# A change to a kernel

A Trainium2 kernel in raw Bass. Each change is traced through the code before it is run; then its result is given, and at the end why.

## The inputs

From the reference program:

~~~python
D_MODEL = 1024
BATCH = 1
SEQ = 2048
DEPTH = 1
CHUNK = 64
N_META = 16
LEAD_PAD = CHUNK - N_META
EPS = 1e-6
MIX_WIDTH = D_MODEL
M_HEADS = 4
M_WIDTH = MIX_WIDTH // 2
M_HEAD_DIM = M_WIDTH // M_HEADS
CONV_K = 4
G_HEADS = 4
G_WIDTH = MIX_WIDTH - M_WIDTH
G_V_DIM = G_WIDTH // G_HEADS
G_K_DIM = G_V_DIM // 2
G_K_WIDTH = G_HEADS * G_K_DIM
G_RANK = 16
G_TAU = 16.0
N_GROUPS = 4
EXPERTS_PER_GROUP = 8
N_EXPERTS = N_GROUPS * EXPERTS_PER_GROUP
TOP_K = 2
D_EXPERT = D_MODEL // 4
EXPERT_BLOCK = 128
IN_SPLITS = (2 * M_WIDTH, M_WIDTH, M_WIDTH, M_HEADS, M_HEADS, G_K_WIDTH, G_K_WIDTH, G_WIDTH, G_WIDTH, G_RANK)
IN_WIDTH = sum(IN_SPLITS)
F32 = jnp.float32
kernel_name = "hybrid_mlstm_gla_hiermoe"
_drawn_inputs = setup_inputs
def setup_inputs(seed: int = 0) -> dict:
    key = jax.random.key(seed)
    ks = jax.random.split(key, 24)
    nrm = lambda k, shape, scale: jax.random.normal(k, shape, F32) * scale
    gains = lambda k, shape: 1.0 + nrm(k, shape, 0.02)
    gate_b = jnp.stack([nrm(ks[6], (DEPTH, M_HEADS), 0.1),
                        jnp.linspace(3.0, 6.0, M_HEADS, dtype=F32) + nrm(ks[7], (DEPTH, M_HEADS), 0.1)], axis=1)
    return {
        "x": nrm(ks[0], (BATCH, SEQ, D_MODEL), 1.0),
        "meta_tokens": nrm(ks[1], (N_META, D_MODEL), 1.0),
        "norm1_g": gains(ks[2], (DEPTH, D_MODEL)),
        "w_in": nrm(ks[3], (DEPTH, D_MODEL, IN_WIDTH), D_MODEL ** -0.5),
        "conv_w": nrm(ks[4], (DEPTH, CONV_K, 2 * M_WIDTH), CONV_K ** -0.5),
        "conv_b": nrm(ks[5], (DEPTH, 2 * M_WIDTH), 0.02),
        "gate_b": gate_b,
        "m_norm_g": gains(ks[8], (DEPTH, M_WIDTH)),
        "a_w2": nrm(ks[9], (DEPTH, G_RANK, G_K_WIDTH), G_RANK ** -0.5),
        "a_b": nrm(ks[10], (DEPTH, G_K_WIDTH), 0.1),
        "g_norm_g": gains(ks[11], (DEPTH, G_WIDTH)),
        "w_out": nrm(ks[12], (DEPTH, MIX_WIDTH, D_MODEL), MIX_WIDTH ** -0.5),
        "norm2_g": gains(ks[13], (DEPTH, D_MODEL)),
        "wr_g": nrm(ks[14], (DEPTH, D_MODEL, N_GROUPS), D_MODEL ** -0.5),
        "br_g": nrm(ks[15], (DEPTH, N_GROUPS), 0.01),
        "wr_e": nrm(ks[16], (DEPTH, D_MODEL, N_EXPERTS), D_MODEL ** -0.5),
        "br_e": nrm(ks[17], (DEPTH, N_EXPERTS), 0.01),
        "w_gate": nrm(ks[18], (DEPTH, N_EXPERTS, D_MODEL, D_EXPERT), D_MODEL ** -0.5),
        "w_up": nrm(ks[19], (DEPTH, N_EXPERTS, D_MODEL, D_EXPERT), D_MODEL ** -0.5),
        "w_down": nrm(ks[20], (DEPTH, N_EXPERTS, D_EXPERT, D_MODEL), D_EXPERT ** -0.5),
        "final_norm_g": gains(ks[21], (D_MODEL,)),
    }
def setup_inputs(seed=0):
    import zlib
    import numpy as np
    out = dict(_drawn_inputs(seed))
    spreads = {}
    factors = {'conv_b': 4.298,
     'm_norm_g': 12.048,
     'g_norm_g': 9.703,
     'br_g': 64.0,
     'br_e': 19.248,
     'final_norm_g': 7.541,
     'norm2_g': 4.149}
    for name, (base, spread) in spreads.items():
        noise = np.random.default_rng([zlib.crc32(name.encode()), seed]).standard_normal(out[name].shape)
        drawn = base * np.exp(spread * noise) if base else spread * noise
        out[name] = __import__('jax').numpy.asarray(drawn.astype(out[name].dtype))
    for name, factor in factors.items():
        out[name] = (out[name] * factor).astype(out[name].dtype)
    return out
~~~

## The kernel

This version passes the check below. Parts that the changes do not touch are left out, as marked.

~~~python
import math
from contextlib import ExitStack
import concourse.bass as bass
from concourse import mybir
D_MODEL, SEQ, N_META = 1024, 2048, 16
EPS = 1e-6
M_HEADS, M_DIM, CONV_K = 4, 128, 4
G_HEADS, G_V, G_K, G_RANK, G_TAU = 4, 128, 64, 16, 16.0
M_WIDTH, G_WIDTH, G_KW = M_HEADS * M_DIM, G_HEADS * G_V, G_HEADS * G_K
N_GROUPS, PER_GROUP = 4, 8
N_EXPERTS = N_GROUPS * PER_GROUP
TOP_K, D_EXPERT = 2, 256
P = 128
KT = D_MODEL // P
CHUNKS = 1 + SEQ // P
PAD = P - N_META
TILES = SEQ // P
# ... lines 18 to 27 left out
MISC = 2 * M_HEADS + G_RANK
LN_QK = math.log(M_DIM ** -0.5 / 4)
# ... lines 30 to 38 stand in the diff
R_CONVB = R_CONVW + CONV_K * KT
R_AB = R_CONVB + KT
# ... lines 41 to 45 left out
I32 = mybir.dt.int32
# ... lines 47 to 50 left out
def wait(eng, sem, value):
    if not (isinstance(value, int) and value <= 0):
        eng.wait_ge(sem, value)
# ... lines 54 to 71 left out
def mixer_phase(nc, t, c_all):
    vec, ident, mhalf, eps_col = c_all["vec"], c_all["ident"], c_all["mhalf"], c_all["eps_col"]
    views = c_all["views"]
    ctx = ExitStack()
    with ctx:
        def sb(name, shape, dt=F32):
            return ctx.enter_context(nc.sbuf_tensor(name, shape, dt))
        def sem(name):
            return ctx.enter_context(nc.semaphore(name))
# ... lines 81 to 102 left out
        rows = {n: sb("row_" + n, [M_HEADS, P]) for n in
# ... lines 104 to 138 left out
        bank = [ctx.enter_context(nc.psum_tensor(f"bank{i}", [P, 512], F32)) for i in range(8)]
        w_loaded = [sem(f"w_loaded{i}") for i in range(8)]
        vec_loaded, small_loaded = sem("vec_loaded"), sem("small_loaded")
        vec_T, vec_ready = sem("vec_T"), sem("vec_ready")
        consts, consts_v, x_zeroed = sem("consts"), sem("consts_v"), sem("x_zeroed")
# ... lines 144 to 147 left out
        v_ready, v_out, o_ready, o_out = sem("v_ready"), sem("v_out"), sem("o_ready"), sem("o_out")
# ... lines 149 to 165 left out
        og_used, y_ready, yT_ready, yT_out, yT_stored = (sem("og_used"), sem("y_ready"), sem("yT_ready"),
                                                         sem("yT_out"), sem("yT_stored"))
# ... lines 168 to 173 stand in the diff
            mix(0, 0)
            with eng.Fori(0, N_LOOP) as j:
# ... lines 176 to 186 left out
        def _(sp):
# ... lines 188 to 190 left out
            for src, row in ((t["norm1_g"], R_NORM1), (t["conv_w"], R_CONVW), (t["conv_b"], R_CONVB),
                             (t["a_b"], R_AB), (t["m_norm_g"], R_MG), (t["g_norm_g"], R_GG)):
                count = src.shape[0] * src.shape[1] // P
# ... lines 194 to 224 left out
        def _(pool):
            n = [0]
            def link(ins):
                n[0] += 1
                ins.then_inc(pool_seq, 1)
                pool.wait_ge(pool_seq, n[0])
            pool.memset(x_in[:, :], 0.0).then_inc(x_zeroed, 1)
            link(pool.memset(ident[:, :], 0.0))
            link(pool.affine_select(out=ident[:, :], in_=ident[:, :], compare_op=ALU.not_equal, fill=1.0, base=0,
                                    pattern=[[-1, P]], channel_multiplier=1))
# ... lines 235 to 238 left out
            link(pool.affine_select(out=cmask[:, :], in_=cmask[:, :], compare_op=ALU.is_ge, fill=NEG, base=0,
                                    pattern=[[1, P]], channel_multiplier=-1))
            for i, half in enumerate(LEVELS):
# ... lines 242 to 245 left out
                link(pool.affine_select(out=lmask_f.rearrange("p (b r) -> p b r", r=size),
                                        in_=lmask_f.rearrange("p (b r) -> p b r", r=size), compare_op=ALU.is_ge,
                                        fill=0.0, base=0, pattern=[[-size, P // size], [0, size]], channel_multiplier=1))
                link(pool.affine_select(out=lmask_f.rearrange("p (b r) -> p b r", r=size),
                                        in_=lmask_f.rearrange("p (b r) -> p b r", r=size), compare_op=ALU.is_ge,
                                        fill=0.0, base=half - 1, pattern=[[size, P // size], [0, size]],
                                        channel_multiplier=-1))
# ... lines 253 to 257 left out
            def x_power(m):
                pool.wait_ge(x_ss, m + 1)
                pool.tensor_tensor(xms[:, :], xss[:, :], eps_col[:, :], ALU.add).then_inc(pool_seq, 1)
                n[0] += 1
                pool.wait_ge(pool_seq, n[0])
# ... lines 263 to 265 left out
            def mix(c, par):
# ... lines 267 to 270 left out
                pool.sem_clear(pool_seq)
                n[0] = 0
            pool.sem_clear(pool_seq)
            n[0] = 0
            def before_last():
                for k in range(KT):
                    at_k = slice(k * D_MODEL, (k + 1) * D_MODEL)
                    pool.wait_ge(w_out_hi, k + 1)
# ... lines 279 to 286 stand in the diff
            n = [0]
            def link(ins):
                n[0] += 1
                ins.then_inc(act_seq, 1)
                act.wait_ge(act_seq, n[0])
            def x_norm(m):
# ... lines 293 to 299 left out
                nc.scalar.activation(xn[:, :], x_in[:, :], ACT.Copy, scale=xrs[:, :]).then_inc(xn_ready, 1)
# ... lines 301 to 335 left out
            def mix(c, par):
# ... lines 337 to 363 left out
                nc.scalar.activation(cth[:, :, :], acc[:, :, :], ACT.Tanh, scale=0.5).then_inc(conv_tanh, 1)
# ... lines 365 to 377 left out
                if last:
                    for k in range(KT):
                        if k % (KT // 2) == 0:
                            act.wait_ge(w_out_loaded[k // (KT // 2)], 16)
                        w_k = views["w_raw"][:, k * D_MODEL:(k + 1) * D_MODEL]
# ... lines 383 to 390 stand in the diff
                        x_norm(c + 2)
                    out_v(c + 1, nxt)
                act.wait_ge(h_ready, c + 1)
                nc.scalar.activation(sq, y[:, 0:M_WIDTH], ACT.Square).then_inc(sqm_ready, 1)
# ... lines 395 to 594 left out
        def _(v):
            n = [0]
            def step(ins):
                n[0] += 1
                ins.then_inc(dve_seq, 1)
            def settle():
                v.wait_ge(dve_seq, n[0])
            def link(ins):
                step(ins)
                settle()
# ... lines 605 to 635 left out
            def mix(c, par):
# ... lines 637 to 660 left out
                for j in range(CONV_K):
                    for i in range(KT):
                        w = vec[:, R_CONVW + j * KT + i:R_CONVW + j * KT + i + 1]
                        src = conv_in[par][:, i, j:j + P]
# ... lines 665 to 768 left out
                for h in range(M_HEADS):
                    src = bank[4 - 2 * (h // 2)][:, (h % 2) * 256:(h % 2) * 256 + M_DIM + 1]
# ... lines 771 to 807 left out
                v.sem_clear(dve_seq)
                n[0] = 0
            settle()
            v.sem_clear(dve_seq)
            n[0] = 0
            chunk_program(v, mix)
def router_phase(nc, t, c, h_all, logits):
    ctx = ExitStack()
    with ctx:
        def sb(name, shape, dt=F32):
            return ctx.enter_context(nc.sbuf_tensor(name, shape, dt))
        def sem(name):
            return ctx.enter_context(nc.semaphore(name))
# ... lines 821 to 825 left out
        wr = sb("wr", [P, KT, N_GROUPS + N_EXPERTS])
# ... lines 827 to 832 stand in the diff
        r_loaded, g_loaded, zeroed, zeros_stored = sem("wr_loaded"), sem("g2_loaded"), sem("zeroed"), sem("zeros_stored")
        xn_free = [sem(f"xn2_free{p}") for p in range(2)]
        y_hi_out, y_lo_out = sem("y_hi_out"), sem("y_lo_out")
        o1_ready, o_ready, h1_ready, h_ready, h_kept = (sem("o1_ready"), sem("o2_ready"), sem("h1_ready"), sem("h2_ready"),
# ... lines 837 to 840 left out
        pool_seq = sem("pool_seq2")
# ... lines 842 to 851 left out
        def _(sp):
            sp.dma_start(g2[:, :], t["norm2_g"].partition_broadcast(P)).then_inc(g_loaded, 16)
            sp.dma_start(wr[:, :, 0:N_GROUPS], t["wr_g"].rearrange("(p k) n -> p k n", k=KT)).then_inc(r_loaded, 16)
# ... lines 855 to 861 stand in the diff
                    sp.wait_ge(y_lo_out, i + 1)
                    sp.dma_start(yT[p], at(t["yT"], i + 3)).then_inc(y_loaded[p], 16)
                sp.wait_ge(xn_ready, i + 1)
                sp.dma_start(at(t["xn2"], i), xn[p].rearrange("q k p -> q (k p)")).then_inc(xn_free[p], 16)
                if within(i, 2):
                    sp.wait_ge(h_kept, i + 1)
                    sp.dma_start(h[p], at(t["x"], i + 2)).then_inc(x_loaded[p], 16)
                for k in range(ZERO_BLOCKS // TILES):
                    sp.dma_start(at(t["y_slots"], i * (ZERO_BLOCKS // TILES) + (FULL_BLOCKS + k)),
                                 zeros).then_inc(zeros_stored, 16)
# ... lines 872 to 887 stand in the diff
                pool.wait_ge(pool_seq, 1)
                pool.sem_clear(pool_seq)
                pool.tensor_tensor(rs[:, :], ms[:, :], c["mhalf"][:, 0:1], ALU.pow).then_inc(rs_ready, 1)
            tiles(pool, body)
        @block.scalar
        def _(act):
            def high(i, j, p):
                act.wait_ge(y_loaded[p], (j + 1) * 16)
                wait(act, o_ready, i - 1)
                wait(act, y_lo_out, i - 1)
                nc.scalar.activation(y_hi[p], yT[p], ACT.Copy).then_inc(y_hi_out, 1)
            def square(i, j, p):
                act.wait_ge(h_ready, i + 1)
                wait(act, rs_ready, i)
                nc.scalar.activation(sq, h[p], ACT.Square, scale=D_MODEL ** -0.5, accum_out=ss[:, :]).then_inc(ss_ready, 1)
# ... lines 903 to 910 left out
            def body(i, j, p):
                if within(i, 2):
                    high(i + 2, j + 1, p)
                route(i, j, p)
                if within(i, 1):
                    square(i + 1, j + p, 1 - p)
            tiles(act, body)
        @block.tensor
        def _(pe):
# ... lines 920 to 938 left out
            def body(i, j, p):
                if within(i, 1):
                    project1(i + 1, j + p, 1 - p)
                pe.wait_ge(xn_ready, i + 1)
                for k in range(KT):
                    mm = nc.tensor.transpose(bank[4 + k // 4][:, (k % 4) * P:(k % 4 + 1) * P], xn[p][:, k, :],
                                             c["ident"][:, :])
                    if k % 4 == 3:
                        mm.then_inc(xT_ready, 1)
                if within(i, 1):
                    project2(i + 1, j + p, 1 - p)
                pe.wait_ge(xT_out, i * 2 + 2)
                pe.wait_ge(lg_free, i + 1)
                for k in range(KT):
                    mm = nc.tensor.matmul(bank[6][:, 0:N_GROUPS + N_EXPERTS], xT[:, k, :], wr[:, k, :],
                                          start=(k == 0), stop=(k == KT - 1))
                mm.then_inc(lg_ready, 1)
            tiles(pe, body)
        @block.vector
        def _(v):
# ... lines 959 to 961 left out
            def residual(i, j, p):
# ... lines 963 to 965 left out
                v.wait_ge(o_ready, i + 1)
                nc.vector.tensor_tensor(h[p][:, 512:], h[p][:, 512:], bank[2 * p + 1][:, :], ALU.add).then_inc(h_ready, 1)
            def normed(i, j, p):
# ... lines 969 to 972 left out
                nc.vector.scalar_tensor_tensor(xn[p], h[p].rearrange("t (p k) -> t k p", k=KT), rs[:, :],
                                               g2[:, :].rearrange("t (p k) -> t k p", k=KT),
                                               ALU.mult, ALU.mult).then_inc(xn_ready, 1)
            def kept(i, j, p):
                dst = h_all[:, i, :] if isinstance(i, int) else h_all[:, bass.ds(i, 1), :].rearrange("p o c -> p (o c)")
# ... lines 978 to 984 stand in the diff
            def body(i, j, p):
                if within(i, 2):
                    low(i + 2, j + 1, p)
                if within(i, 1):
                    residual(i + 1, j + p, 1 - p)
                    normed(i + 1, j + p, 1 - p)
                v.wait_ge(lg_ready, i + 1)
                dst = logits[:, i, :] if isinstance(i, int) else logits[:, bass.ds(i, 1), :].rearrange("p o c -> p (o c)")
                nc.vector.tensor_tensor(dst, bank[6][:, 0:N_GROUPS + N_EXPERTS], br[:, :], ALU.add).then_inc(lg_free, 1)
                if within(i, 1):
                    kept(i + 1, j + p, 1 - p)
            tiles(v, body)
            v.wait_ge(lg_free, TILES + 1)
def experts_phase(nc, t, c, h_all, logits):
    ctx = ExitStack()
    with ctx:
        def sb(name, shape, dt=F32):
            return ctx.enter_context(nc.sbuf_tensor(name, shape, dt))
        def sem(name):
            return ctx.enter_context(nc.semaphore(name))
        E, G, NT = N_EXPERTS, N_GROUPS, TILES
        w_size = KT * D_EXPERT
# ... lines 1007 to 1027 stand in the diff
        slotv = sb("slotv", [P, NT, E])
        ohg = sb("ohg", [P, NT, G])
        gt = sb("group_work", [P, NT, G])[:, :, :]
# ... lines 1031 to 1034 left out
        slot_f = [sb(f"slot_f{i}", [P, NT]) for i in range(2)]
        slot_i = [sb(f"slot_i{i}", [P, NT], I32) for i in range(2)]
        cnt = sb("cnt", [P, E])
# ... lines 1038 to 1068 stand in the diff
        yb_free = [sem(f"yb_free{p}") for p in range(2)]
        got = [sem(f"got{r}") for r in range(RING)]
        sum_ready, fss_ready, frs_ready, o_ready = sem("sum_ready"), sem("fss_ready"), sem("frs_ready"), sem("o_ready3")
        o_stored = [sem(f"o_stored{r}") for r in range(RING)]
        dve_seq, pool_seq = sem("dve_seq3"), sem("pool_seq3")
# ... lines 1074 to 1085 stand in the diff
                def src(name, k):
                    w = t[name][e:e + 1] if isinstance(e, int) else t[name][bass.ds(e, 1)]
                    return w.rearrange("o (p k) f -> (o p) (k f)", k=k)
                for i, (name, k) in enumerate((("w_gate", KT), ("w_up", KT), ("w_down", D_EXPERT // P))):
                    sp.dma_start(w_slot[:, s, i * w_size:(i + 1) * w_size], src(name, k)).then_inc(w_loaded[s], 16)
            for s in range(SLOTS):
# ... lines 1092 to 1103 stand in the diff
                    e = j * SLOTS + s
# ... lines 1105 to 1164 stand in the diff
                r = i % RING
# ... lines 1166 to 1175 stand in the diff
                pool.wait_ge(fss_ready, i + 1)
                pool.tensor_tensor(fms[:, :], fss[:, :], c["eps_col"][:, :], ALU.add).then_inc(pool_seq, 1)
                pool.wait_ge(pool_seq, i + 1)
                wait(pool, o_ready, i - 1)
                pool.tensor_tensor(frs[:, i % 2:i % 2 + 1], fms[:, :], c["mhalf"][:, 0:1], ALU.pow).then_inc(frs_ready, 1)
        @block.scalar
        def _(act):
            act.wait_ge(exm, 1)
            nc.scalar.activation(gt, gt, ACT.Exp).then_inc(exm_done, 1)
            act.wait_ge(exm, 2)
            nc.scalar.activation(ex[:, :], ex[:, :], ACT.Exp).then_inc(exm_done, 1)
            act.wait_ge(tables, 1)
            def silu(b, p):
                act.wait_ge(gu_ready, b + 1)
# ... lines 1190 to 1229 stand in the diff
                                  min_val=0, max_val=E - 1)
                pe.wait_ge(xT_out, b + 1)
                for s in range(SLOTS):
                    pe.wait_ge(w_loaded[s], ((e + (SLOTS - s)) // SLOTS) * 48 + 1)
                slot = e % SLOTS
                for i in range(2):
                    for k in range(KT):
                        w = w_all[:, bass.ds(slot * (3 * KT) + (i * KT + k), 1), :].rearrange("p o f -> p (o f)")
# ... lines 1238 to 1253 stand in the diff
                for half in range(2):
                    for i in range(2):
                        w = w_all[:, bass.ds(slot * (3 * KT) + (2 * KT + (i * D_MODEL + half * 512) // D_EXPERT), 2), :]
                        mm = nc.tensor.matmul(bank[5 + half][:, :], hidT[:, i, :], w.rearrange("p o f -> p (o f)"),
                                              start=(i == 0), stop=(i == 1))
                mm.then_inc(d_ready, 1)
            blocks(pe, body)
        @block.vector
        def _(v):
            n = [0]
            def step(ins):
                n[0] += 1
                ins.then_inc(dve_seq, 1)
            def settle():
                v.wait_ge(dve_seq, n[0])
            def link(ins):
                step(ins)
# ... lines 1271 to 1277 stand in the diff
                link(RED(m[:, :], values, axis=AX.X, op=ALU.max))
                link(TT(work, values, m[:, :].unsqueeze(2).to_broadcast(shape), ALU.is_equal))
                link(TT(work, work, iota[:, :].unsqueeze(1).to_broadcast(shape), ALU.mult))
# ... lines 1281 to 1284 left out
            TT(gt, lg, mx[0][:, :].unsqueeze(2).to_broadcast([P, NT, G]), ALU.subtract).then_inc(exm, 1)
# ... lines 1286 to 1291 left out
            TT(lm, oh[0], oh[1], ALU.add).then_inc(oh_ready, 1)
            v.wait_ge(exm_done, 1)
            TT(ex[:, :], mx[2][:, :], mx[1][:, :], ALU.subtract).then_inc(exm, 1)
            link(RED(mx[0][:, :], gt, axis=AX.X, op=ALU.add))
            v.wait_ge(exm_done, 2)
# ... lines 1297 to 1299 left out
            v.wait_ge(rank_ready, 1)
# ... lines 1301 to 1308 left out
            for i in range(NT - 1):
                link(TT(slotv[:, i + 1, :], slotv[:, i, :], tot[:, i, :], ALU.add))
            link(TT(slotv[:, :, :], slotv[:, :, :], bank[0][:, :].rearrange("p (i e) -> p i e", i=NT), ALU.add))
# ... lines 1312 to 1320 stand in the diff
            link(nc.vector.memset(free_i[:, 0:SLOTS], 0))
# ... lines 1322 to 1335 stand in the diff
                for half in range(2):
                    e = nc.vector.tensor_copy(xT[q][:, 4 * half:4 * half + 4, :],
# ... lines 1338 to 1340 left out
                e.then_inc(xT_out, 1)
            def hidden(b, p):
# ... lines 1343 to 1386 stand in the diff
            return ctx.enter_context(nc.sbuf_tensor(name, shape, dt))
        c = {"vec": sb("vec", [P, R_ALL]), "ident": sb("ident", [P, P]), "mhalf": sb("mhalf", [P, M_HEADS + G_HEADS]),
             "eps_col": sb("eps_col", [P, 1])}
        start = -(-nc.sbuf_base // 32) * 32
        c.update({"region": sb("region", [P, KT * IN_WIDTH]), "views": router_views(nc, start)})
        assert nc.sbuf_base >= start + 4 * KT * IN_WIDTH
        for name in ("y_loaded", "x_loaded"):
            c[name] = [ctx.enter_context(nc.semaphore(f"{name}_router{p}")) for p in range(2)]
# ... lines 1395 to 1401 stand in the diff
            "wr_g", "br_g", "wr_e", "br_e", "w_gate", "w_up", "w_down"]
# ... lines 1403 to 1421 left out
~~~

## The check

Each version is built for the chip and then run in the instruction-level simulator with its race detector on. The run must end, and the outputs must be finite and agree with the reference within bounds. A version can fail by a data race, a semaphore race, a deadlock, NaN or inf, wrong values, a read of memory that it has not written, or a refusal by the build. The simulator fills memory that was never written with NaN and refuses most reads of bytes that still belong to an earlier tile. The race detector takes semaphore waits and drains, with what follows from them, as order. Queue order serves between TensorE's matmuls and transposes, except in the row-tile case below; on another engine it does not order a compute instruction's write after an earlier compute instruction's read, whatever the distance. It also counts as data races, when nothing orders them, two engines on one PSUM bank and 32-partition quadrant, reads included; two matmuls from different row tiles of one tiling mode into one bank and quadrant; and two Pool instructions in which different Q7 cores both read or both write the same 16 partitions, the cores being counted from each operand's start partition. A wait on an engine's compute instruction covers its earlier compute instructions. Most reads of SBUF or PSUM bytes last written under another tensor's name are refused, padding included.

## Change 1, to the kernel above

~~~diff
--- before.py
+++ after.py
@@ -30,9 +30,11 @@
 LEVELS = [64, 32, 16, 8, 4, 2, 1]
 NEG = -1e30
 SLOTS = 4
-RING = 4
+XG = 4
+RING = 8
 BLOCKS = (SEQ * TOP_K + N_EXPERTS * (P - 1)) // P + 3
 FULL_BLOCKS = SEQ * TOP_K // P
+NB = BLOCKS - 2
 ZERO_BLOCKS = BLOCKS - 2 - FULL_BLOCKS
 LEVEL_BANKS = [(6, 7), (3, 5)]
 R_NORM1, R_CONVW = 0, KT
@@ -168,6 +170,7 @@
         act_seq, dve_seq, pool_seq = sem("act_seq"), sem("dve_seq"), sem("pool_seq")
         w_out_loaded = [sem(f"w_out_loaded{g}") for g in range(2)]
         w_out_hi, w_out_lo = sem("w_out_hi"), sem("w_out_lo")
+        c_all["mixer_sems"] = range(w_loaded[0].num, w_out_lo.num + 1)
         block = ctx.enter_context(nc.Block())
         N_LOOP = (CHUNKS - 3) // 2
         def chunk_program(eng, mix, before_last=None):
@@ -279,8 +282,6 @@
                     pool.tensor_tensor(views["w_lo"][:, at_k], views["w_raw"][:, at_k],
                                        views["w_hi"][:, at_k].bitcast(F32), ALU.subtract).then_inc(w_out_lo, 1)
                 pool.wait_ge(w_out_lo, KT)
-                pool.sem_clear(w_out_lo)
-                pool.sem_clear(w_out_hi)
             chunk_program(pool, mix, before_last)
         @block.scalar
         def _(act):
@@ -383,8 +384,6 @@
                         link(nc.scalar.activation(w_k, w_k, ACT.Copy, scale=vec[:, R_MG + k:R_MG + k + 1]))
                         nc.scalar.activation(views["w_hi"][:, k * D_MODEL:(k + 1) * D_MODEL], w_k,
                                              ACT.Copy).then_inc(w_out_hi, 1)
-                    for g in range(2):
-                        act.sem_clear(w_out_loaded[g])
                 if not last:
                     out_qkg(c + 1, nxt)
                     if not (isinstance(c, int) and c + 2 >= CHUNKS):
@@ -827,6 +826,7 @@
         br = sb("br", [P, N_GROUPS + N_EXPERTS])
         xT = sb("xn2T", [P, KT, P])
         g2 = sb("g2", [P, D_MODEL])
+        iota_i = sb("iota_i", [P, P], I32)
         ss, ms, rs = sb("ss2", [P, 1]), sb("ms2", [P, 1]), sb("rs2", [P, 1])
         bank = [ctx.enter_context(nc.psum_tensor(f"rbank{i}", [P, 512], F32)) for i in range(8)]
         y_loaded, x_loaded = c["y_loaded"], c["x_loaded"]
@@ -855,7 +855,6 @@
             sp.dma_start(wr[:, :, N_GROUPS:], t["wr_e"].rearrange("(p k) n -> p k n", k=KT)).then_inc(r_loaded, 16)
             sp.dma_start(br[:, 0:N_GROUPS], t["br_g"].partition_broadcast(P)).then_inc(r_loaded, 16)
             sp.dma_start(br[:, N_GROUPS:], t["br_e"].partition_broadcast(P)).then_inc(r_loaded, 16)
-            sp.dma_start(c["gf"][:, :], t["final_norm_g"].partition_broadcast(P)).then_inc(g_loaded, 16)
             sp.wait_ge(zeroed, 1)
             def body(i, j, p):
                 if within(i, 2):
@@ -872,16 +871,34 @@
             tiles(sp, body)
             for p in range(2):
                 sp.wait_ge(xn_free[p], 1 + 16 * TILES // 2)
-            sp.wait_ge(g_loaded, 32)
             sp.wait_ge(zeros_stored, 16 * ZERO_BLOCKS)
         @block.gpsimd
         def _(pool):
+            pool.sem_clear(c["mixer_sems"])
             pool.memset(c["zero"][:, :], 0.0).then_inc(pool_seq, 1)
             for p in range(2):
                 pool.sem_inc(xn_free[p], 1)
             pool.wait_ge(pool_seq, 1)
             pool.sem_clear(pool_seq)
             pool.memset(zeros, 0.0).then_inc(zeroed, 1)
+            n = [0]
+            def link(ins):
+                n[0] += 1
+                ins.then_inc(pool_seq, 1)
+                pool.wait_ge(pool_seq, n[0])
+            link(pool.memset(c["zero_i"][:, :], 0))
+            link(pool.memset(c["ones"][:, :], 1.0))
+            link(pool.memset(c["tri"][:, :], 1.0))
+            link(pool.affine_select(out=c["tri"][:, :], in_=c["tri"][:, :], compare_op=ALU.is_ge, fill=0.0, base=-1,
+                                    pattern=[[1, P]], channel_multiplier=-1))
+            for name, pattern, base, partition in (("iota_e", [[1, N_EXPERTS]], -N_EXPERTS, 0),
+                                                   ("iota_g", [[1, N_GROUPS]], -N_GROUPS, 0),
+                                                   ("iota_b", [[1, NB]], 0, 0), ("iota_p", [[1, P]], 0, 0),
+                                                   ("tok", [[P, TILES]], 0, 1)):
+                width = pattern[0][1]
+                link(pool.iota(iota_i[:, 0:width], pattern=pattern, base=base, channel_multiplier=partition))
+                link(pool.tensor_copy(c[name][:, :], iota_i[:, 0:width]))
+            pool.sem_clear(pool_seq)
             def body(i, j, p):
                 pool.wait_ge(ss_ready, i + 1)
                 pool.tensor_tensor(ms[:, :], ss[:, :], c["eps_col"][:, :], ALU.add).then_inc(pool_seq, 1)
@@ -978,7 +995,7 @@
                 nc.vector.tensor_tensor(dst, h[p], c["zero"][:, 0:1].to_broadcast([P, D_MODEL]), ALU.add).then_inc(h_kept, 1)
             low(0, 0, 0)
             low(1, 0, 1)
-            v.wait_ge(g_loaded, 32)
+            v.wait_ge(g_loaded, 16)
             residual(0, 0, 0)
             normed(0, 0, 0)
             kept(0, 0, 0)
@@ -1007,21 +1024,16 @@
         region = c["region"]
         w_all = region[:, 0:SLOTS * 3 * w_size].rearrange("p (m f) -> p m f", f=D_EXPERT)
         w_slot = w_all[:, :, :].rearrange("p (s m) f -> p s (m f)", s=SLOTS)
+        sums = region[:, 0:RING * 2 * D_MODEL].rearrange("p (r d) -> p r d", r=RING)
         rest = region[:, SLOTS * 3 * w_size:SLOTS * 3 * w_size + 4 * D_MODEL].rearrange("p (b d) -> p b d", d=D_MODEL)
-        xg_all, xT_all, y_all = rest[:, 0:2, :], rest[:, 2:4, :], sb("yb", [P, 2, D_MODEL])
-        xg = [xg_all[:, p, :].rearrange("q (a b) -> q a b", a=KT) for p in range(2)]
+        xg_all, xT_all, y_all = sb("xg", [P, XG, D_MODEL]), rest[:, 0:2, :], rest[:, 2:4, :]
+        xg = [xg_all[:, r, :].rearrange("q (a b) -> q a b", a=KT) for r in range(XG)]
         xT = [xT_all[:, p, :].rearrange("q (a b) -> q a b", a=KT) for p in range(2)]
         sg = sb("silu_gate", [P, D_EXPERT])
         hid = [sb(f"hid{p}", [P, 2, P]) for p in range(2)]
         hidT = sb("hidT", [P, 2, P])
         yb = [y_all[:, p, :] for p in range(2)]
-        iota_e = sb("iota_e", [P, E])
-        iota_g = sb("iota_g", [P, G])
-        iota_i = sb("iota_i", [P, E], I32)
-        tok = sb("tok", [P, NT])
-        tok_i = sb("tok_i", [P, NT], I32)
-        tri = sb("tri", [P, P])
-        ones = sb("ones", [P, P])
+        iota_e, iota_g, tri, ones = c["iota_e"], c["iota_g"], c["tri"], c["ones"]
         work = y_all[:, :, :].rearrange("p a (b i e) -> p (a b) i e", b=2, e=E)
         oh = [work[:, i] for i in range(2)]
         lm, tmp = work[:, 2], work[:, 3]
@@ -1038,31 +1050,27 @@
         cnt_i = sb("cnt_i", [P, E], I32)
         pad_end = sb("pad_end", [P, E])
         start = sb("start", [P, E])
-        NB = BLOCKS - 2
-        blk_i = xg_all[0:1, :, :].rearrange("p a (b e) -> p (a b) e", e=E).bitcast(I32)
         blk = xT_all[0:1, :, :].rearrange("p a (b e) -> p (a b) e", e=E)
         exp_f = sb("exp_f", [1, NB])
         exp_i = sb("exp_i", [1, BLOCKS], I32)
         free_i = sb("free_i", [1, E], I32)
         nblk_i = sb("nblk_i", [1, 1], I32)
-        zrow = sb("zrow", [BLOCKS, P])
-        srow = sb("srow", [BLOCKS, P])
-        sidT = sb("sidT", [P, BLOCKS])
-        cur = [sb(f"cur{p}", [P, 1], I32) for p in range(2)]
-        cur2 = [sb(f"cur2{p}", [P, 1], I32) for p in range(2)]
-        zero_i = sb("zero_i", [P, 1], I32)
-        zero_f = sb("zero_f", [P, 1])
-        fsq = xg_all[:, 0, :]
+        pos_hot = xg_all[:, :, :].rearrange("p a (b q) -> p (a b) q", q=P)
+        blk_hot = y_all[:, :, :].rearrange("p a (b q) -> p (a b) q", q=NB)
+        pos_f = [sb(f"pos_f{i}", [P, NT]) for i in range(2)]
+        blk_i = [sb(f"blk_i{i}", [P, NT], I32) for i in range(2)]
+        blk_f = [sb(f"blk_f{i}", [P, NT]) for i in range(2)]
+        sid = sb("sid", [P, NB + XG], I32)
+        cur = [sb(f"cur{r}", [P, 1], I32) for r in range(XG)]
+        fsq, gf = xg_all[:, 0, :], xg_all[:, 1, :]
         fss, fms, frs = sb("fss", [P, 1]), sb("fms", [P, 1]), sb("frs", [P, 2])
         bank = [ctx.enter_context(nc.psum_tensor(f"ebank{i}", [P, 512], F32)) for i in range(8)]
         w_loaded = [sem(f"expert_loaded{i}") for i in range(SLOTS)]
-        consts, zeros_out, scattered, srow_loaded, sidT_ready = (sem("consts3"), sem("zeros_out"), sem("scattered"),
-                                                                 sem("srow_loaded"), sem("sidT_ready"))
-        tables, slots_ready, oh_ready, rank_ready, exm, exm_done = (sem("tables"), sem("slots_ready"), sem("oh_ready"),
+        hot_ready, sid_ready, gf_loaded, xg_done = sem("hot_ready"), sem("sid_ready"), sem("gf_loaded"), sem("xg_done")
+        tables, oh_ready, rank_ready, exm, exm_done = (sem("tables"), sem("oh_ready"),
                                                                     sem("rank_ready"), sem("exm"), sem("exm_done"))
         sid_out = sem("sid_out")
-        cur_ready = sem("cur_ready")
-        xg_loaded = [sem(f"xg_loaded{p}") for p in range(2)]
+        xg_loaded = [sem(f"xg_loaded{r}") for r in range(XG)]
         xt_ready, xT_out, gu_ready, sg_ready, h_ready = (sem("xt_ready"), sem("xT_out3"), sem("gu_ready"),
                                                          sem("sg_ready"), sem("h_ready3"))
         ht_ready, hT_out, d_ready, ya_out, yb_out = sem("ht_ready"), sem("hT_out"), sem("d_ready"), sem("ya_out"), sem("yb_out")
@@ -1074,12 +1082,15 @@
         block = ctx.enter_context(nc.Block())
         def blocks(eng, body):
             n = eng.value_load(nblk_i[0:1, 0:1], min_val=SEQ * TOP_K // P, max_val=BLOCKS - 3)
-            with eng.Fori(0, (BLOCKS - 2) // 2) as j:
-                for q in range(2):
-                    b = j * 2 + (1 + q)
+            with eng.Fori(0, NB // XG) as j:
+                for q in range(XG):
+                    b = j * XG + (1 + q)
                     with eng.If(b < n + 1):
-                        body(b, j, 1 - q)
+                        body(b, j, q)
             return n
+        def ring(j, q, ahead):
+            k = 1 + q + ahead
+            return k % XG, j + (k // XG + 1)
         @block.sync
         def _(sp):
             def load(e, s):
@@ -1092,12 +1103,8 @@
                 sp.sem_inc(w_loaded[s], 1)
             for p in range(2):
                 sp.sem_inc(yb_free[p], 1)
-            sp.wait_ge(consts, 1)
-            sp.dma_start(t["slot_tok"].rearrange("(b p) o -> b (p o)", p=P), zrow[:, :]).then_inc(zeros_out, 16)
             for s in range(SLOTS):
                 load(s, s)
-            sp.wait_ge(scattered, 16 * 2 * NT)
-            sp.dma_start(srow[:, :], t["slot_tok"].rearrange("(b p) o -> b (p o)", p=P)).then_inc(srow_loaded, 16)
             sp.wait_ge(tables, 1)
             with sp.Fori(1, E // SLOTS) as j:
                 for s in range(SLOTS):
@@ -1105,60 +1112,35 @@
                     done = sp.value_load(free_i[0:1, bass.ds(e, 1)], min_val=0, max_val=BLOCKS)
                     sp.wait_ge(d_ready, done + 1)
                     load(e, s)
+            sp.wait_ge(xg_done, 1)
+            sp.dma_start(gf, t["final_norm_g"].partition_broadcast(P)).then_inc(gf_loaded, 16)
             for i in range(NT):
                 sp.wait_ge(o_ready, i + 1)
-                sp.dma_start(t["out"][i], w_slot[:, i % RING, 0:D_MODEL]).then_inc(o_stored[i % RING], 16)
+                sp.dma_start(t["out"][i], sums[:, i % RING, 0:D_MODEL]).then_inc(o_stored[i % RING], 16)
             for r in range(RING):
                 sp.wait_ge(o_stored[r], 16 * (NT // RING))
         @block.gpsimd
         def _(pool):
-            n = [0]
-            def link(ins):
-                n[0] += 1
-                ins.then_inc(pool_seq, 1)
-                pool.wait_ge(pool_seq, n[0])
-            link(pool.memset(zrow[:, :], 0.0))
-            link(pool.memset(zero_i[:, :], 0))
-            link(pool.memset(zero_f[:, :], 0.0))
-            link(pool.memset(ones[:, :], 1.0))
-            link(pool.memset(tri[:, :], 1.0))
-            link(pool.affine_select(out=tri[:, :], in_=tri[:, :], compare_op=ALU.is_ge, fill=0.0, base=-1,
-                                    pattern=[[1, P]], channel_multiplier=-1))
-            link(pool.iota(iota_i[:, :], pattern=[[1, E]], base=-E, channel_multiplier=0))
-            link(pool.tensor_copy(iota_e[:, :], iota_i[:, :]))
-            link(pool.iota(iota_i[:, 0:G], pattern=[[1, G]], base=-G, channel_multiplier=0))
-            link(pool.tensor_copy(iota_g[:, :], iota_i[:, 0:G]))
-            link(pool.iota(tok_i[:, :], pattern=[[P, NT]], base=0, channel_multiplier=1))
-            link(pool.tensor_copy(tok[:, :], tok_i[:, :]))
-            link(pool.iota(blk_i, pattern=[[1, NB], [0, E]], base=0, channel_multiplier=0))
-            pool.tensor_copy(blk, blk_i).then_inc(consts, 1)
-            pool.wait_ge(consts, 1)
-            pool.wait_ge(zeros_out, 16)
-            pool.wait_ge(slots_ready, 1)
-            for i in range(NT):
-                for k in range(TOP_K):
-                    pool.indirect_dma_start(t["slot_tok"], bass.IndirectOffsetOnAxis(ap=slot_i[k][:, i:i + 1], axis=0),
-                                            tok[:, i:i + 1], None).then_inc(scattered, 16)
             rows = t["xn2"].rearrange("i p c -> (i p) c")
-            def gather(b, q):
-                pool.wait_ge(cur_ready, b + 1)
-                pool.tensor_tensor(cur2[q][:, :], cur[q][:, :], zero_i[:, :], ALU.add).then_inc(pool_seq, 1)
+            def gather(b, r):
+                src = sid[:, b:b + 1] if isinstance(b, int) else sid[:, bass.ds(b, 1)]
+                pool.tensor_tensor(cur[r][:, :], src, c["zero_i"][:, :], ALU.add).then_inc(pool_seq, 1)
                 pool.wait_ge(pool_seq, 1)
                 pool.sem_clear(pool_seq)
-                pool.indirect_dma_start(xg_all[:, q, :], None, rows,
-                                        bass.IndirectOffsetOnAxis(ap=cur2[q][:, 0:1], axis=0)).then_inc(xg_loaded[q], 16)
-            pool.sem_clear(pool_seq)
-            gather(0, 0)
-            gather(1, 1)
-            def body(b, j, p):
+                pool.indirect_dma_start(xg_all[:, r, :], None, rows,
+                                        bass.IndirectOffsetOnAxis(ap=cur[r][:, 0:1], axis=0)).then_inc(xg_loaded[r], 16)
+            pool.wait_ge(sid_ready, 1)
+            for r in range(XG):
+                gather(r, r)
+            def body(b, j, q):
                 pool.wait_ge(xt_ready, b)
-                gather(b + 1, 1 - p)
+                gather(b + (XG - 1), ring(j, q, XG - 1)[0])
             nb = blocks(pool, body)
             y_rows = t["y_slots"].rearrange("b p c -> (b p) c")
             pool.wait_ge(d_ready, nb + 1)
             for p in range(2):
                 pool.wait_ge(yb_free[p], ((nb + (1 - p)) >> 1) * 16 + 1)
-            pool.tensor_tensor(cur2[0][:, :], cur[0][:, :], zero_i[:, :], ALU.add).then_inc(pool_seq, 1)
+            pool.tensor_tensor(cur[0][:, :], slot_i[0][:, 0:1], c["zero_i"][:, :], ALU.add).then_inc(pool_seq, 1)
             pool.wait_ge(pool_seq, 1)
             pool.sem_clear(pool_seq)
             def collect(i):
@@ -1166,10 +1148,13 @@
                 if i >= RING:
                     pool.wait_ge(o_stored[r], 16 * (i // RING))
                 for k in range(TOP_K):
-                    pool.indirect_dma_start(w_slot[:, r, k * D_MODEL:(k + 1) * D_MODEL], None, y_rows,
+                    pool.indirect_dma_start(sums[:, r, k * D_MODEL:(k + 1) * D_MODEL], None, y_rows,
                                             bass.IndirectOffsetOnAxis(ap=slot_i[k][:, i:i + 1], axis=0)).then_inc(got[r], 16)
             for i in range(RING - 1):
                 collect(i)
+            for r in range(XG):
+                pool.wait_ge(xg_loaded[r], ((nb + (2 * XG - 1 - r)) >> 2) * 16)
+            pool.sem_inc(xg_done, 1)
             for i in range(NT):
                 if i + RING - 1 < NT:
                     collect(i + RING - 1)
@@ -1190,40 +1175,44 @@
                 wait(act, h_ready, b)
                 nc.scalar.activation(sg[:, :], bank[2 + p][:, 0:D_EXPERT], ACT.Silu).then_inc(sg_ready, 1)
             silu(0, 0)
-            def body(b, j, p):
+            def body(b, j, q):
+                p = (1 + q) % 2
                 silu(b, p)
                 act.wait_ge(ht_ready, b)
                 nc.scalar.activation(hidT[:, :, :], bank[4][:, 0:2 * P].rearrange("p (a b) -> p a b", a=2),
                                      ACT.Copy).then_inc(hT_out, 1)
                 act.wait_ge(d_ready, b + 1)
-                act.wait_ge(yb_free[1 - p], j * 16 + 1)
+                act.wait_ge(yb_free[1 - p], (j * 2 + q // 2) * 16 + 1)
                 nc.scalar.activation(yb[1 - p][:, 0:512], bank[5][:, :], ACT.Copy).then_inc(ya_out, 1)
                 act.wait_ge(yb_out, b)
                 act.wait_ge(ya_out, b)
                 act.dma_start(at(t["y_slots"], b - 1), yb[1 - p][:, :]).then_inc(yb_free[1 - p], 16)
             blocks(act, body)
+            act.wait_ge(xg_done, 1)
             for i in range(NT):
                 act.wait_ge(sum_ready, i + 1)
                 wait(act, frs_ready, i)
-                nc.scalar.activation(fsq, w_slot[:, i % RING, 0:D_MODEL], ACT.Square, scale=D_MODEL ** -0.5,
+                nc.scalar.activation(fsq, sums[:, i % RING, 0:D_MODEL], ACT.Square, scale=D_MODEL ** -0.5,
                                      accum_out=fss[:, :]).then_inc(fss_ready, 1)
         @block.tensor
         def _(pe):
             pe.sem_inc(d_ready, 1)
-            pe.wait_ge(consts, 1)
             pe.wait_ge(oh_ready, 1)
             flat = lm.rearrange("p a b -> p (a b)")
             nc.tensor.matmul(bank[0][:, :], tri[:, :], flat, start=True, stop=True)
             nc.tensor.matmul(bank[1][:, :], ones[:, :], flat, start=True, stop=True).then_inc(rank_ready, 1)
-            pe.wait_ge(srow_loaded, 16)
+            for i in range(TOP_K * NT):
+                if i % NT == 0:
+                    pe.wait_ge(hot_ready, i // NT + 1)
+                mm = nc.tensor.matmul(bank[7][:, 0:NB], pos_hot[:, i, :], blk_hot[:, i, :], start=(i == 0),
+                                      stop=(i == TOP_K * NT - 1))
+            mm.then_inc(sid_out, 1)
             pe.wait_ge(tables, 1)
-            nc.tensor.transpose(bank[7][:, 0:BLOCKS], srow[:, :], c["ident"][0:BLOCKS, 0:BLOCKS]).then_inc(sidT_ready, 1)
-            pe.wait_ge(sid_out, 1)
-            def transpose_x(b, q, count):
-                pe.wait_ge(xg_loaded[q], count)
+            def transpose_x(b, r, count):
+                pe.wait_ge(xg_loaded[r], count * 16)
                 wait(pe, xT_out, b)
                 for k in range(KT):
-                    mm = nc.tensor.transpose(bank[k // 4][:, (k % 4) * P:(k % 4 + 1) * P], xg[q][:, k, :], c["ident"][:, :])
+                    mm = nc.tensor.transpose(bank[k // 4][:, (k % 4) * P:(k % 4 + 1) * P], xg[r][:, k, :], c["ident"][:, :])
                 mm.then_inc(xt_ready, 1)
             def gate_up(b, p):
                 e = pe.value_load(exp_i[0:1, b:b + 1] if isinstance(b, int) else exp_i[0:1, bass.ds(b, 1)],
@@ -1238,16 +1227,17 @@
                         mm = nc.tensor.matmul(bank[2 + p][:, i * D_EXPERT:(i + 1) * D_EXPERT], xT[p][:, k, :], w,
                                               start=(k == 0), stop=(k == KT - 1))
                 mm.then_inc(gu_ready, 1)
-            transpose_x(0, 0, 16)
+            transpose_x(0, 0, 1)
             gate_up(0, 0)
-            transpose_x(1, 1, 16)
-            def body(b, j, p):
+            transpose_x(1, 1, 1)
+            def body(b, j, q):
+                p = (1 + q) % 2
                 gate_up(b, p)
                 pe.wait_ge(h_ready, b)
                 for i in range(2):
                     mm = nc.tensor.transpose(bank[4][:, i * P:(i + 1) * P], hid[1 - p][:, i, :], c["ident"][:, :])
                 mm.then_inc(ht_ready, 1)
-                transpose_x(b + 1, 1 - p, (j + 2) * 16)
+                transpose_x(b + 1, *ring(j, q, 1))
                 e = pe.value_load(exp_i[0:1, bass.ds(b - 1, 1)], min_val=0, max_val=E - 1)
                 slot = e % SLOTS
                 pe.wait_ge(hT_out, b)
@@ -1271,7 +1261,6 @@
                 settle()
             TT, TS, STT, RED = (nc.vector.tensor_tensor, nc.vector.tensor_scalar, nc.vector.scalar_tensor_tensor,
                                 nc.vector.tensor_reduce)
-            v.wait_ge(consts, 1)
             lg, le = logits[:, :, 0:G], logits[:, :, G:]
             def first_max(one_hot, values, m, work, iota, width):
                 shape = [P, NT, width]
@@ -1312,9 +1301,25 @@
             for k in range(TOP_K):
                 link(TT(tmp, oh[k], slotv[:, :, :], ALU.mult))
                 link(RED(slot_f[k][:, :], tmp, axis=AX.X, op=ALU.add))
-            link(nc.vector.tensor_copy(slot_i[0][:, :], slot_f[0][:, :]))
-            nc.vector.tensor_copy(slot_i[1][:, :], slot_f[1][:, :]).then_inc(slots_ready, 1)
-            link(TT(blk, blk, pad_end[0:1, :].unsqueeze(1).to_broadcast([1, NB, E]), ALU.is_ge))
+            for k in range(TOP_K):
+                link(nc.vector.tensor_copy(slot_i[k][:, :], slot_f[k][:, :]))
+                link(TS(blk_i[k][:, :], slot_i[k][:, :], P.bit_length() - 1, None, ALU.arith_shift_right))
+                link(nc.vector.tensor_copy(blk_f[k][:, :], blk_i[k][:, :]))
+                step(STT(pos_f[k][:, :], blk_f[k][:, :], -float(P), slot_f[k][:, :], ALU.mult, ALU.add))
+            settle()
+            for k in range(TOP_K):
+                step(TT(blk_hot[:, k * NT:(k + 1) * NT, :], c["iota_b"][:, :].unsqueeze(1).to_broadcast([P, NT, NB]),
+                        blk_f[k][:, :].unsqueeze(2).to_broadcast([P, NT, NB]), ALU.is_equal))
+                for i in range(NT):
+                    step(TS(pos_hot[:, k * NT + i, :], c["iota_p"][:, :], pos_f[k][:, i:i + 1], c["tok"][:, i:i + 1],
+                            ALU.is_equal, ALU.mult))
+                settle()
+                nc.vector.memset(sid[:, NB + 2 * k:NB + 2 * k + 2], 0).then_inc(hot_ready, 1)
+            v.wait_ge(sid_out, 1)
+            v.wait_ge(hot_ready, 2)
+            nc.vector.tensor_copy(sid[:, 0:NB], bank[7][:, 0:NB]).then_inc(sid_ready, 1)
+            link(TT(blk, c["iota_b"][0:1, :].unsqueeze(2).to_broadcast([1, NB, E]),
+                    pad_end[0:1, :].unsqueeze(1).to_broadcast([1, NB, E]), ALU.is_ge))
             link(RED(exp_f[:, :], blk, axis=AX.X, op=ALU.add))
             link(nc.vector.memset(exp_i[:, NB:], 0))
             link(TS(exp_i[:, 0:NB], exp_f[:, :], float(E - 1), None, ALU.min))
@@ -1322,14 +1327,9 @@
             link(nc.vector.tensor_copy(free_i[:, SLOTS:], pad_end[0:1, 0:E - SLOTS]))
             nc.vector.tensor_copy(nblk_i[:, :], pad_end[0:1, E - 1:E]).then_inc(tables, 1)
             v.wait_ge(tables, 1)
-            v.wait_ge(sidT_ready, 1)
-            nc.vector.tensor_copy(sidT[:, :], bank[7][:, 0:BLOCKS]).then_inc(sid_out, 1)
-            v.wait_ge(sid_out, 1)
+            v.wait_ge(sid_ready, 1)
             v.sem_clear(dve_seq)
             n[0] = 0
-            def index(b, q):
-                src = sidT[:, b:b + 1] if isinstance(b, int) else sidT[:, bass.ds(b, 1)]
-                TT(cur[q][:, :], src, zero_f[:, :], ALU.add).then_inc(cur_ready, 1)
             def out_x(b, q):
                 v.wait_ge(xt_ready, b + 1)
                 wait(v, gu_ready, b - 1)
@@ -1343,44 +1343,41 @@
                 v.wait_ge(sg_ready, b + 1)
                 TT(hid[p][:, :, :], sg[:, :].rearrange("t (q j) -> t j q", j=2),
                    bank[2 + p][:, D_EXPERT:].rearrange("t (q j) -> t j q", j=2), ALU.mult).then_inc(h_ready, 1)
-            index(0, 0)
-            index(1, 1)
             out_x(0, 0)
             hidden(0, 0)
             out_x(1, 1)
             v.wait_ge(dve_seq, 2)
             v.sem_clear(dve_seq)
-            def body(b, j, p):
-                v.wait_ge(xg_loaded[1 - p], (j + 1) * 16)
-                index(b + 1, 1 - p)
+            def body(b, j, q):
+                p = (1 + q) % 2
                 hidden(b, p)
                 out_x(b + 1, 1 - p)
                 v.wait_ge(d_ready, b + 1)
-                v.wait_ge(yb_free[1 - p], j * 16 + 1)
+                v.wait_ge(yb_free[1 - p], (j * 2 + q // 2) * 16 + 1)
                 nc.vector.tensor_copy(yb[1 - p][:, 512:], bank[6][:, :]).then_inc(yb_out, 1)
                 v.wait_ge(dve_seq, 1)
                 v.sem_clear(dve_seq)
             blocks(v, body)
+            v.wait_ge(gf_loaded, 16)
             for i in range(NT):
                 r = i % RING
-                a, b = w_slot[:, r, 0:D_MODEL], w_slot[:, r, D_MODEL:2 * D_MODEL]
+                a, b = sums[:, r, 0:D_MODEL], sums[:, r, D_MODEL:2 * D_MODEL]
                 v.wait_ge(got[r], 32 * (i // RING + 1))
                 link(STT(a, a, wt[0][:, i:i + 1], h_all[:, i, :], ALU.mult, ALU.add))
                 STT(a, b, wt[1][:, i:i + 1], a, ALU.mult, ALU.add).then_inc(sum_ready, 1)
                 if i:
-                    finish(nc, v, c, w_slot, frs, frs_ready, o_ready, sum_ready, i - 1)
-            finish(nc, v, c, w_slot, frs, frs_ready, o_ready, sum_ready, NT - 1)
-def finish(nc, v, c, w_slot, frs, frs_ready, o_ready, sum_ready, i):
-    a = w_slot[:, i % RING, 0:D_MODEL]
+                    finish(nc, v, gf, sums, frs, frs_ready, o_ready, sum_ready, i - 1)
+            finish(nc, v, gf, sums, frs, frs_ready, o_ready, sum_ready, NT - 1)
+def finish(nc, v, gf, sums, frs, frs_ready, o_ready, sum_ready, i):
+    a = sums[:, i % RING, 0:D_MODEL]
     v.wait_ge(frs_ready, i + 1)
     v.wait_ge(sum_ready, i + 1)
-    nc.vector.scalar_tensor_tensor(a, a, frs[:, i % 2:i % 2 + 1], c["gf"][:, :], ALU.mult, ALU.mult).then_inc(o_ready, 1)
+    nc.vector.scalar_tensor_tensor(a, a, frs[:, i % 2:i % 2 + 1], gf, ALU.mult, ALU.mult).then_inc(o_ready, 1)
 def build(nc, t):
     t = dict(t)
     t["yT"] = nc.dram_tensor("yT_dram", (CHUNKS, P, D_MODEL), F32).ap()
     t["xn2"] = nc.dram_tensor("xn2_dram", (TILES, P, D_MODEL), F32).ap()
-    t["slot_tok"] = nc.dram_tensor("slot_tok", (BLOCKS * P, 1), F32).ap()
-    t["y_slots"] = nc.dram_tensor("y_slots", (BLOCKS - 2, P, D_MODEL), F32).ap()
+    t["y_slots"] = nc.dram_tensor("y_slots", (NB, P, D_MODEL), F32).ap()
     ctx = ExitStack()
     with ctx:
         def sb(name, shape, dt=F32):
@@ -1395,7 +1392,11 @@
         mixer_phase(nc, t, c)
         h_all = sb("h_all", [P, TILES, D_MODEL])
         logits = sb("logits", [P, TILES, N_GROUPS + N_EXPERTS])
-        c["gf"], c["zero"] = sb("gf", [P, D_MODEL]), sb("zero", [P, 1])
+        c["zero"], c["zero_i"] = sb("zero", [P, 1]), sb("zero_i", [P, 1], I32)
+        c["tri"], c["ones"] = sb("tri", [P, P]), sb("ones", [P, P])
+        c["iota_e"], c["iota_g"] = sb("iota_e", [P, N_EXPERTS]), sb("iota_g", [P, N_GROUPS])
+        c["iota_b"], c["iota_p"] = sb("iota_b", [P, NB]), sb("iota_p", [P, P])
+        c["tok"] = sb("tok", [P, TILES])
         router_phase(nc, t, c, h_all, logits)
         experts_phase(nc, t, c, h_all, logits)
 _WEIGHTS = ["norm1_g", "w_in", "conv_w", "conv_b", "gate_b", "m_norm_g", "a_w2", "a_b", "g_norm_g", "w_out", "norm2_g",
~~~

### Trace

1. Hunks in order.
 - Constants: XG=4, RING=8, NB=BLOCKS-2.
 - Mixer: `mixer_sems` range added; clears of `w_out_lo`, `w_out_hi`, `w_out_loaded` dropped.
 - Router: `iota_i`; `gf` load dropped, `g_loaded` waits 32→16; Pool clears the range and builds `zero_i`, `ones`, `tri`, iotas, `tok`.
 - Experts, storage: `sums` over `region`; `xg` a tensor of 4 buffers; xT and y in `rest`; `pos_hot`, `blk_hot`, `sid`, `cur[4]`.
 - Experts, flow: scatter through `slot_tok` replaced by 32 matmuls into bank 7; block loop of 4; gather 3 ahead; `xg_done`, `gf_loaded`; `finish` on `sums`.
 - Build: constants in `c`, `slot_tok` gone.

2. Sizes. BLOCKS = 8160//128+3 = 66, NB = 64, NB//XG = 16 trips, b = 1..64, n at most 63. `sums` takes 8·2048 = 16384 floats; weights take 24576; `rest` ends at 28672 of 28864. `pos_hot` is 32×128 = 4096 floats, exactly xg. `blk_hot` is 32×64 = 2048, exactly y. `blk` is 64×32 = 2048, exactly xT.

3. Space in bytes, padded to 32: vec about 256, ident 512, mhalf and eps 64, region 115456, h_all 65536, logits 2304, giving 184128. New constants 2080: 186208. xg 16384: 202592. sg, hid, hidT 4096: 206688. slotv, ohg, gt 2560: 209248. slot_f, slot_i 256, count tables 512, exp/free/nblk 704: 210720. pos_f, blk_i, blk_f, sid, cur, fss group 896: 211616. The limit is about 208 KiB. The deciding lines 1031 to 1034 are left out; small vectors fit in about 1,200 bytes, a separate 2048-byte `tot` would not. The total cannot be closed.

4. Does clearing `mixer_sems` in the router hit live counters? The router's semaphores come from the same allocator, whose reuse rule is not printed. The passing code cleared the last-allocated mixer counters and left counters such as `w_loaded` without a printed clear, which is consistent with first-freed-first-reused numbers reached only in the experts phase. Experts sheds 7 semaphores and gains 14, so more reuse follows, and the range covers it. No printed line shows an overlap with a router semaphore.

5. Router constants. Every Pool write passes through `link`, so iota_i's reuse is waited. `sem_clear(pool_seq)` follows a met wait, and body again waits for 1. `zeroed` is a separate semaphore. `g_loaded` receives only g2's 16. iota and memset are on SBUF, legal for Pool.

6. Slot arithmetic. `P.bit_length() - 1` is 7; an int32 shift gives blocks 0..62. pos = slot − 128·block. The TS uses two fp32 `[P,1]` scalars, one dtype. Matmul output [pos, block] = sum of tok·1, at most 2047; unused places are 0 and gather row 0, finite. `start` only at i=0, `stop` at 31, all in bank 7, one group.

7. Does `blk_hot` destroy `oh`? It overlays `work`, but both slot_f are made through `link` before, and lm's PE reads are covered by `rank_ready`. PE reads of k=0 wait `hot_ready` 1, k=1 wait 2; a `settle()` stands before each increment. Closed.

8. `sid` columns 64..67 are zeroed by the memsets; columns 0..63 come from bank 7 after `sid_out`. Pool waits `sid_ready`, which also follows PE's last read of pos_hot, so gathers may overwrite xg. The highest index is b+3 = 67 at b=64, inside 68.

9. Ring. b = 4j+1+q. Gather b+3 uses slot (4+q)%4 = q, that of block b−1; `xt_ready >= b` says that block is transposed, hence loaded. PE for b+1: j=0,q=0 gives slot 2, count 1; q=2 gives slot 0, count 2; j=15,q=3 gives slot 1, count 17 = 65//4+1. All agree. One gather per semaphore is in flight. y: p=(1+q)%2; q=2,j=0 treats block 2 with yb[0], earlier uses 1, wait 17. Correct.

10. Sums and gf. Pool waits `d_ready` nb+1, which covers all down matmuls and the transpose of nb+1. Final xg waits: slot r gets (nb+7−r)>>2 gathers; nb=32 gives 9,9,9,9 for blocks 0..35. Correct. Then `xg_done` releases ScalarE's fsq and the gf load. Deadlock? collect 0..6 needs no store; collect(8) at i=1 needs row 0 stored, which needs `frs_ready` 1 from i=0 and got[1], both available. No cycle. Weight loads still landing under `sums`: PE's `gate_up` at b = nb always takes expert 31, whatever the routing, and waits all four slots at 8·48+1.

11. The write after the loop: `pool.tensor_tensor(cur[0][:, :], slot_i[0][:, 0:1], ...)`. Who still reads cur[0]? Gathers run to nb+3, while PE transposes only to nb+1. If nb%4 is 2, gather nb+2 uses cur[0]; if nb%4 is 1, gather nb+3 does. The `xg_loaded` waits stand only after this write. If the offset read belongs to the DMA, nothing orders it for those nb. If it belongs to the Pool instruction, nb+2's read is covered by the next gather's `pool_seq` wait, but nb+3's is not. The Trainium skill's page on DMA gives the completion semaphore as the ordering an author has. For nb%4 of 0 or 3 the write is clean. nb depends on the drawn routing and cannot be computed here.

12. Remaining: banks 0 and 1 are read by DVE before `tables`, and PE writes them after it. DVE's `blk` on xT is linked before out_x. ScalarE's fsq rewrites wait `frs_ready` i. Closed.

13. Weighing. No fault is certain on every schedule. The open risks are the unordered overwrite of cur[0], for about half of the possible nb, and the unclosed space total. The riskiest new access otherwise, gathers three ahead into xg, is closed by `pool.wait_ge(xt_ready, b)`. A pass is the more likely forecast, with a data race as the main alternative.

Verdict before the run: it passes the check (chance of passing: 62 in 100).

### Result

The version read memory that it had not written, or went out of bounds.

~~~text
RuntimeError: Attempt to read data for sbuf tensor nblk_i (id: 141) accessed memory that's potentially conflicting with
  - ones_gk (line 80, 
~~~

## Trying a fix

The message refuses a read of `nblk_i`, id 141, because its bytes were last written as `ones_gk`. Line 80, after shifting by two lines, is the return of the mixer's `sb`, so it belongs to `ones_gk`; the list is cut there. `blocks` reads the count with `eng.value_load(nblk_i[0:1, 0:1], ...)`, and VectorE writes it just before `tables`. PE, ScalarE and VectorE wait for `tables`. Pool used to follow it through `cur_ready`; the change's `pool.wait_ge(sid_ready, 1)` replaced that, but `sid_ready` now precedes the block table and the write of `nblk_i`. After four gathers Pool reads the old bytes. A repair needs Pool's own wait on `tables` before `blocks`; placed there, the gathers can still start early. SP's `free_i` and PE's `exp_i` reads already follow `tables`.

~~~diff
--- before.py
+++ after.py
@@ -1136,4 +1136,5 @@
                 pool.wait_ge(xt_ready, b)
                 gather(b + (XG - 1), ring(j, q, XG - 1)[0])
+            pool.wait_ge(tables, 1)
             nb = blocks(pool, body)
             y_rows = t["y_slots"].rearrange("b p c -> (b p) c")
~~~

`tables` rises once, on the instruction that writes `nblk_i`, and is never cleared in printed lines, so Pool reads a finished count. VectorE's way from `sid_ready` to `tables` needs nothing from Pool, so no cycle arises and no space is added. The loop now runs for the first time, which may expose the overwrite of `cur[0]` after it: step 11's order is missing for about half of the possible `nb`. A pass remains somewhat likelier. Chance of passing: 62 in 100.

The patched version passed the check.

The pass confirms that Pool lacked order behind `tables`; the patched version was not run on a chip. The patch cures the fault and gives up no loop work: the body's first `xt_ready` wait already needs PE past `tables`. "For about half of the possible `nb`" holds only if the DMA reads the offsets late; otherwise only `nb%4` of 1 is open. Moving the final `xg_loaded` waits before the `cur[0]` write would close it. "A repair needs Pool's own wait on `tables`" is too strict: a wait before `blocks` on a count that is raised only behind a wait for `tables` and needs nothing from Pool's loop, such as the first of `xt_ready`, would also order the read.

## Why change 1 failed

The check's rule decides the case: most reads of SBUF or PSUM bytes last written under another tensor's name are refused, and Pool's `value_load` of `nblk_i` is one of them. Before the change, `pool.wait_ge(cur_ready, b + 1)` protected the count, because `index` ran after `v.wait_ge(tables, 1)`.

A chip could be harmed too (not run): the Trainium skill's architecture overview says engines synchronize only through semaphores, so Pool could take leftover bytes as its block count and gather or wait for the wrong number of blocks.

The trace in hindsight. No step visited Pool's `value_load` of the block count. Step 8 closed `sid` with "Pool waits `sid_ready`" and never asked what else Pool reads afterwards. Step 1 noted the scatter's replacement but did not list the waits removed with it. Step 13's list of open risks therefore left out the one that failed.

Step 8's column 67 at b=64 is unreachable: n is at most 63, so the body's last b is 63 and the last column is 66. Step 5's "Every Pool write passes through `link`" is too wide: the memsets of `zero` and `zeros` do not; the constants that the change adds do.

Step 11 doubted the overwrite of `cur[0]`. The patched version keeps those lines; its pass shows no objection on that run and settles nothing about a chip. Step 3's open space total did not stop the build.

To carry over. When a change replaces a producer's semaphore by one raised earlier, list every later access on the waiting engine, `value_load` of loop bounds included, and check that the new wait, or another one before the access, still orders it after the accesses it must follow.
